# Rescheduled weight preparation between phases, reordered first products of the next phase, and a PSUM home for the next norm's sum of squares

A Trainium2 kernel in Tile, reviewed for correctness before it was run.

## The reference

~~~python
import math
import jax, jax.numpy as jnp
from jax import lax
import numpy as np
D_MODEL = 1024
BATCH = 1
SEQ = 512
DEPTH = 1
N_HEADS = 8
HEAD_DIM = 64
ATT_WIDTH = N_HEADS * HEAD_DIM
PATTERNS = ((128, 1), (512, 4), (2048, 16))
SSM_GROUPS = 16
SSM_GROUP_CH = 16
SSM_WIDTH = SSM_GROUPS * SSM_GROUP_CH
SSM_STATE = 64
D_FF = 2048
CONV_W = 3
IN_WIDTH = 3 * ATT_WIDTH + SSM_WIDTH + 2 * D_MODEL
EPS = 1e-6
NEG_INF = -1e30
def _rmsnorm(x, g):
    x32 = x.astype(jnp.float32)
    y = x32 * lax.rsqrt(jnp.mean(x32 * x32, axis=-1, keepdims=True) + EPS)
    return y.astype(x.dtype) * g
def _modulate(x, g, shift, scale):
    return _rmsnorm(x, g) * (1 + scale[:, None, :]) + shift[:, None, :]
def _alibi_slopes():
    return np.array([2.0 ** (-8.0 * (h + 1) / N_HEADS) for h in range(N_HEADS)], dtype=np.float32)
def _dilated_window_attention(q, k, v, slopes, window, dilation):
    b, s, h, hd = q.shape
    w = window // dilation
    L = s // dilation
    nb = -(-L // w)
    Lp = nb * w
    X = b * dilation
    def to_sub(t):
        t = t.reshape(b, L, dilation, h, hd).transpose(0, 2, 3, 1, 4)
        return t.reshape(X, h, L, hd)
    qs, ks, vs = to_sub(q), to_sub(k), to_sub(v)
    qb = jnp.pad(qs, ((0, 0), (0, 0), (0, Lp - L), (0, 0))).reshape(X, h, nb, w, hd)
    kp = jnp.pad(ks, ((0, 0), (0, 0), (w, Lp - L), (0, 0)))
    vp = jnp.pad(vs, ((0, 0), (0, 0), (w, Lp - L), (0, 0)))
    kb = jnp.concatenate([kp[:, :, :Lp].reshape(X, h, nb, w, hd),
                          kp[:, :, w:].reshape(X, h, nb, w, hd)], axis=3)
    vb = jnp.concatenate([vp[:, :, :Lp].reshape(X, h, nb, w, hd),
                          vp[:, :, w:].reshape(X, h, nb, w, hd)], axis=3)
    a_idx = np.arange(w)[:, None]
    j_idx = np.arange(2 * w)[None, :]
    dist = (w + a_idx - j_idx).astype(np.float32)
    kpos = np.arange(nb)[:, None, None] * w - w + j_idx[None]
    valid = (dist[None] >= 0) & (dist[None] <= w) & (kpos >= 0)
    bias = -(slopes[:, None, None] * dilation) * dist[None]
    scale = HEAD_DIM ** -0.5
    sc = jnp.einsum('xhnqd,xhnkd->xhnqk', qb, kb).astype(jnp.float32) * scale
    sc = jnp.where(valid, sc + bias[:, None], NEG_INF)
    m = jnp.max(sc, axis=-1, keepdims=True)
    p = jnp.exp(sc - m)
    den = jnp.sum(p, axis=-1, keepdims=True)
    o = jnp.einsum('xhnqk,xhnkd->xhnqd', p, vb.astype(jnp.float32)) / den
    lse = (m + jnp.log(den))[..., 0]
    o = o.reshape(X, h, Lp, hd)[:, :, :L].reshape(b, dilation, h, L, hd)
    o = o.transpose(0, 3, 1, 2, 4).reshape(b, s, h, hd)
    lse = lse.reshape(X, h, Lp)[:, :, :L].reshape(b, dilation, h, L)
    lse = lse.transpose(0, 3, 1, 2).reshape(b, s, h)
    return o, lse
def _s5_branch(u, a_re, a_im, log_dt, b_re, b_im, c_re, c_im, d_skip, w_glu, b_glu):
    f32 = jnp.float32
    bsz, s, _ = u.shape
    lr, li = a_re.astype(f32), a_im.astype(f32)
    dt = jnp.exp(log_dt.astype(f32))[:, None]
    mag = jnp.exp(lr * dt)
    ang = li * dt
    ab_re, ab_im = mag * jnp.cos(ang), mag * jnp.sin(ang)
    nr, ni = ab_re - 1.0, ab_im
    den = lr * lr + li * li
    f_re = (nr * lr + ni * li) / den
    f_im = (ni * lr - nr * li) / den
    br, bi = b_re.astype(f32), b_im.astype(f32)
    bb_re = f_re[..., None] * br - f_im[..., None] * bi
    bb_im = f_re[..., None] * bi + f_im[..., None] * br
    ug = u.astype(f32).reshape(bsz, s, SSM_GROUPS, SSM_GROUP_CH)
    bu_re = jnp.einsum('bsgc,gnc->bsgn', ug, bb_re)
    bu_im = jnp.einsum('bsgc,gnc->bsgn', ug, bb_im)
    a_re_t = jnp.broadcast_to(ab_re, bu_re.shape)
    a_im_t = jnp.broadcast_to(ab_im, bu_re.shape)
    def combine(left, right):
        ar1, ai1, xr1, xi1 = left
        ar2, ai2, xr2, xi2 = right
        return (ar2 * ar1 - ai2 * ai1,
                ar2 * ai1 + ai2 * ar1,
                ar2 * xr1 - ai2 * xi1 + xr2,
                ar2 * xi1 + ai2 * xr1 + xi2)
    _, _, xr, xi = lax.associative_scan(combine, (a_re_t, a_im_t, bu_re, bu_im), axis=1)
    y = (jnp.einsum('bsgn,gcn->bsgc', xr, c_re.astype(f32))
         - jnp.einsum('bsgn,gcn->bsgc', xi, c_im.astype(f32))
         + d_skip.astype(f32).reshape(SSM_GROUPS, SSM_GROUP_CH) * ug)
    y = y.reshape(bsz, s, SSM_WIDTH).astype(u.dtype)
    y = jax.nn.gelu(y)
    return y * jax.nn.sigmoid(y @ w_glu + b_glu)
def _hybrid_mixer(u, w_in, b_gate, a_re, a_im, log_dt, b_re, b_im, c_re, c_im,
                  d_skip, w_glu, b_glu, w_proj_att, w_proj_ssm, w_out):
    bsz, s, _ = u.shape
    proj = u @ w_in
    q, k, v, us, g_att, g_ssm = jnp.split(
        proj, [ATT_WIDTH, 2 * ATT_WIDTH, 3 * ATT_WIDTH, 3 * ATT_WIDTH + SSM_WIDTH,
               3 * ATT_WIDTH + SSM_WIDTH + D_MODEL], axis=-1)
    q = q.reshape(bsz, s, N_HEADS, HEAD_DIM)
    k = k.reshape(bsz, s, N_HEADS, HEAD_DIM)
    v = v.reshape(bsz, s, N_HEADS, HEAD_DIM)
    slopes = _alibi_slopes()
    outs, lses = [], []
    for window, dilation in PATTERNS:
        o, lse = _dilated_window_attention(q, k, v, slopes, window, dilation)
        outs.append(o)
        lses.append(lse)
    wts = jax.nn.softmax(jnp.stack(lses, axis=0), axis=0)
    o_att = jnp.sum(wts[..., None] * jnp.stack(outs, axis=0), axis=0)
    o_att = o_att.reshape(bsz, s, ATT_WIDTH).astype(u.dtype)
    y_att = o_att @ w_proj_att
    y_ssm = _s5_branch(us, a_re, a_im, log_dt, b_re, b_im, c_re, c_im,
                       d_skip, w_glu, b_glu) @ w_proj_ssm
    gb_att, gb_ssm = jnp.split(b_gate, 2, axis=-1)
    merged = jax.nn.sigmoid(g_att + gb_att) * y_att + jax.nn.sigmoid(g_ssm + gb_ssm) * y_ssm
    return merged @ w_out
def _conv_ffn(u, w_up, w_conv, b_conv, w_down):
    s = u.shape[1]
    a, val = jnp.split(u @ w_up, 2, axis=-1)
    ap = jnp.pad(a, ((0, 0), (CONV_W - 1, 0), (0, 0)))
    conv = b_conv
    for j in range(CONV_W):
        conv = conv + w_conv[j] * ap[:, CONV_W - 1 - j:CONV_W - 1 - j + s]
    return (jax.nn.silu(conv) * val) @ w_down
def first_inputs(seed: int = 0) -> dict:
    key = jax.random.key(seed)
    ks = jax.random.split(key, 32)
    f32 = jnp.float32
    L, D, G, N, C = DEPTH, D_MODEL, SSM_GROUPS, SSM_STATE, SSM_GROUP_CH
    nrm = lambda k, shape, sc: jax.random.normal(k, shape, f32) * sc
    inp = {}
    inp["x"] = nrm(ks[0], (BATCH, SEQ, D), 1.0)
    inp["c"] = nrm(ks[1], (BATCH, D), 1.0)
    inp["w_ada"] = nrm(ks[2], (L, D, 6 * D), 0.5 * D ** -0.5)
    inp["b_ada"] = nrm(ks[3], (L, 6 * D), 0.02)
    inp["g_mix"] = 1.0 + nrm(ks[4], (L, D), 0.02)
    inp["w_in"] = nrm(ks[5], (L, D, IN_WIDTH), D ** -0.5)
    inp["b_gate"] = nrm(ks[6], (L, 2 * D), 0.02)
    inp["a_re"] = -0.5 + nrm(ks[7], (L, G, N), 0.01)
    inp["a_im"] = jnp.pi * jnp.arange(N, dtype=f32)[None, None, :] + nrm(ks[8], (L, G, N), 0.01)
    inp["log_dt"] = jax.random.uniform(ks[9], (L, G), f32, math.log(1e-3), math.log(1e-1))
    inp["b_re"] = nrm(ks[10], (L, G, N, C), (2 * C) ** -0.5)
    inp["b_im"] = nrm(ks[11], (L, G, N, C), (2 * C) ** -0.5)
    inp["c_re"] = nrm(ks[12], (L, G, C, N), (2 * N) ** -0.5)
    inp["c_im"] = nrm(ks[13], (L, G, C, N), (2 * N) ** -0.5)
    inp["d_skip"] = nrm(ks[14], (L, SSM_WIDTH), 1.0)
    inp["w_glu"] = nrm(ks[15], (L, SSM_WIDTH, SSM_WIDTH), SSM_WIDTH ** -0.5)
    inp["b_glu"] = nrm(ks[16], (L, SSM_WIDTH), 0.02)
    inp["w_proj_att"] = nrm(ks[17], (L, ATT_WIDTH, D), ATT_WIDTH ** -0.5)
    inp["w_proj_ssm"] = nrm(ks[18], (L, SSM_WIDTH, D), SSM_WIDTH ** -0.5)
    inp["w_out"] = nrm(ks[19], (L, D, D), D ** -0.5)
    inp["g_ffn"] = 1.0 + nrm(ks[20], (L, D), 0.02)
    inp["w_up"] = nrm(ks[21], (L, D, 2 * D_FF), D ** -0.5)
    inp["w_conv"] = nrm(ks[22], (L, CONV_W, D_FF), CONV_W ** -0.5)
    inp["b_conv"] = nrm(ks[23], (L, D_FF), 0.02)
    inp["w_down"] = nrm(ks[24], (L, D_FF, D), D_FF ** -0.5)
    inp["g_final"] = 1.0 + nrm(ks[25], (D,), 0.02)
    return inp
def first_block(x, c, w_ada, b_ada, g_mix, w_in, b_gate, a_re, a_im, log_dt, b_re, b_im,
              c_re, c_im, d_skip, w_glu, b_glu, w_proj_att, w_proj_ssm, w_out,
              g_ffn, w_up, w_conv, b_conv, w_down, g_final):
    h = x
    c_act = jax.nn.silu(c)
    for l in range(DEPTH):
        mod = c_act @ w_ada[l] + b_ada[l]
        sh1, sc1, gt1, sh2, sc2, gt2 = jnp.split(mod, 6, axis=-1)
        u = _modulate(h, g_mix[l], sh1, sc1)
        h = h + gt1[:, None, :] * _hybrid_mixer(
            u, w_in[l], b_gate[l], a_re[l], a_im[l], log_dt[l], b_re[l], b_im[l],
            c_re[l], c_im[l], d_skip[l], w_glu[l], b_glu[l],
            w_proj_att[l], w_proj_ssm[l], w_out[l])
        u = _modulate(h, g_ffn[l], sh2, sc2)
        h = h + gt2[:, None, :] * _conv_ffn(u, w_up[l], w_conv[l], b_conv[l], w_down[l])
    return _rmsnorm(h, g_final)
DEPTH_2 = 2
MIX_WIDTH = D_MODEL
ATTN_HEADS = 8
ATTN_HEAD_DIM = 64
ATTN_DIM = ATTN_HEADS * ATTN_HEAD_DIM
CONV_DIM = D_MODEL // 4
CONV_WIDTH = 3
POOL_WINDOWS = (2, 4, 8, 16)
N_POOL_GROUPS = len(POOL_WINDOWS)
POOL_DIM = D_MODEL // 4
POOL_GD = POOL_DIM // N_POOL_GROUPS
D_FF_2 = 2816
Q_BLOCK = 128
RMS_EPS = 1e-6
SPLIT_SIZES = (ATTN_DIM, ATTN_DIM, ATTN_DIM, CONV_DIM, CONV_DIM, CONV_DIM, POOL_DIM)
IN_PROJ_WIDTH = sum(SPLIT_SIZES)
SPLIT_POINTS = tuple(int(v) for v in np.cumsum(SPLIT_SIZES)[:-1])
def _rmsnorm_2(x, g):
    x32 = x.astype(jnp.float32)
    y = x32 * lax.rsqrt(jnp.mean(x32 * x32, axis=-1, keepdims=True) + RMS_EPS)
    return (y * g.astype(jnp.float32)).astype(x.dtype)
def _swiglu(h, w_gate, w_up, w_down):
    return (jax.nn.silu(h @ w_gate) * (h @ w_up)) @ w_down
def _stick_breaking_attention(q, k, v):
    B, S, H, dh = q.shape
    nb = S // Q_BLOCK
    scale = 1.0 / math.sqrt(dh)
    kh = k.transpose(0, 2, 1, 3)
    vh = v.transpose(0, 2, 1, 3)
    q_blocks = q.transpose(0, 2, 1, 3).reshape(B, H, nb, Q_BLOCK, dh).transpose(2, 0, 1, 3, 4)
    k_pos = jnp.arange(S)
    def block(args):
        q_blk, start = args
        q_pos = start + jnp.arange(Q_BLOCK)
        z = jnp.einsum('bhqd,bhkd->bhqk', q_blk, kh).astype(jnp.float32) * scale
        mask = k_pos[None, :] < q_pos[:, None]
        log_keep = jnp.where(mask, jax.nn.log_sigmoid(-z), 0.0)
        between = lax.cumsum(log_keep, axis=3, reverse=True) - log_keep
        a = jnp.where(mask, jnp.exp(jax.nn.log_sigmoid(z) + between), 0.0)
        return jnp.einsum('bhqk,bhkd->bhqd', a.astype(vh.dtype), vh)
    out = lax.map(block, (q_blocks, jnp.arange(nb) * Q_BLOCK))
    return out.transpose(1, 0, 3, 2, 4).reshape(B, S, H * dh)
def _short_conv(gate_b, gate_c, h, conv_w):
    S = h.shape[1]
    u = gate_c * h
    u_pad = jnp.pad(u, ((0, 0), (CONV_WIDTH - 1, 0), (0, 0)))
    y = conv_w[0] * u_pad[:, 0:S] + conv_w[1] * u_pad[:, 1:S + 1] + conv_w[2] * u_pad[:, 2:S + 2]
    return gate_b * y
def _multiscale_pool(p, pool_w, pool_scale):
    B, S, C = p.shape
    p32 = p.astype(jnp.float32).reshape(B, S, N_POOL_GROUPS, POOL_GD)
    cs0 = jnp.pad(jnp.cumsum(p32, axis=1), ((0, 0), (1, 0), (0, 0), (0, 0)))
    count_base = jnp.arange(1, S + 1, dtype=jnp.float32)
    outs = []
    for gi, w in enumerate(POOL_WINDOWS):
        lagged = jnp.pad(cs0[:, :S + 1 - w, gi], ((0, 0), (w - 1, 0), (0, 0)))
        mean = (cs0[:, 1:, gi] - lagged) / jnp.minimum(count_base, w)[None, :, None]
        outs.append(mean - p32[:, :, gi])
    d = jnp.stack(outs, axis=2).astype(p.dtype)
    y = jnp.einsum('bsgc,gcd->bsgd', d, pool_w).reshape(B, S, C)
    return y * pool_scale
def _mixer(h, w_in, conv_w, pool_w, pool_scale, w_out):
    B, S, _ = h.shape
    proj = h @ w_in
    q, k, v, gate_b, gate_c, conv_h, pool_in = jnp.split(proj, SPLIT_POINTS, axis=-1)
    q = q.reshape(B, S, ATTN_HEADS, ATTN_HEAD_DIM)
    k = k.reshape(B, S, ATTN_HEADS, ATTN_HEAD_DIM)
    v = v.reshape(B, S, ATTN_HEADS, ATTN_HEAD_DIM)
    attn = _stick_breaking_attention(q, k, v)
    conv = _short_conv(gate_b, gate_c, conv_h, conv_w)
    pool = _multiscale_pool(pool_in, pool_w, pool_scale)
    return jnp.concatenate([attn, conv, pool], axis=-1) @ w_out
def second_inputs(seed: int = 0) -> dict:
    key = jax.random.key(seed)
    ks = jax.random.split(key, 11)
    f32 = jnp.float32
    x = jax.random.normal(ks[0], (BATCH, SEQ, D_MODEL), f32)
    norm_g = 1.0 + 0.05 * jax.random.normal(ks[1], (DEPTH_2, 6, D_MODEL), f32)
    ffn_w_gate = jax.random.normal(ks[2], (DEPTH_2, 2, D_MODEL, D_FF_2), f32) * D_MODEL ** -0.5
    ffn_w_up = jax.random.normal(ks[3], (DEPTH_2, 2, D_MODEL, D_FF_2), f32) * D_MODEL ** -0.5
    ffn_w_down = jax.random.normal(ks[4], (DEPTH_2, 2, D_FF_2, D_MODEL), f32) * D_FF_2 ** -0.5
    w_in = jax.random.normal(ks[5], (DEPTH_2, D_MODEL, IN_PROJ_WIDTH), f32) * D_MODEL ** -0.5
    conv_w = jax.random.normal(ks[6], (DEPTH_2, CONV_WIDTH, CONV_DIM), f32) * CONV_WIDTH ** -0.5
    pool_w = jax.random.normal(ks[7], (DEPTH_2, N_POOL_GROUPS, POOL_GD, POOL_GD), f32) * POOL_GD ** -0.5
    pool_scale = 1.0 + 0.05 * jax.random.normal(ks[8], (DEPTH_2, POOL_DIM), f32)
    w_out = jax.random.normal(ks[9], (DEPTH_2, MIX_WIDTH, D_MODEL), f32) * MIX_WIDTH ** -0.5
    return {"x": x, "norm_g": norm_g, "ffn_w_gate": ffn_w_gate, "ffn_w_up": ffn_w_up,
            "ffn_w_down": ffn_w_down, "w_in": w_in, "conv_w": conv_w, "pool_w": pool_w,
            "pool_scale": pool_scale, "w_out": w_out}
def second_block(x, norm_g, ffn_w_gate, ffn_w_up, ffn_w_down, w_in, conv_w, pool_w, pool_scale, w_out):
    for l in range(DEPTH_2):
        g = norm_g[l]
        f = _swiglu(_rmsnorm_2(x, g[0]), ffn_w_gate[l, 0], ffn_w_up[l, 0], ffn_w_down[l, 0])
        x = x + 0.5 * _rmsnorm_2(f, g[1])
        m = _mixer(_rmsnorm_2(x, g[2]), w_in[l], conv_w[l], pool_w[l], pool_scale[l], w_out[l])
        x = x + _rmsnorm_2(m, g[3])
        f = _swiglu(_rmsnorm_2(x, g[4]), ffn_w_gate[l, 1], ffn_w_up[l, 1], ffn_w_down[l, 1])
        x = x + 0.5 * _rmsnorm_2(f, g[5])
    return x
def setup_inputs(seed=0):
    out = dict(first_inputs(seed))
    for name, value in second_inputs(seed + 1).items():
        if name != "x":
            out[name + "_2"] = value
    return out
def reference(
    x, c, w_ada, b_ada, g_mix, w_in, b_gate, a_re, a_im, log_dt, b_re, b_im, c_re, c_im, d_skip,
    w_glu, b_glu, w_proj_att, w_proj_ssm, w_out, g_ffn, w_up, w_conv, b_conv, w_down, g_final,
    norm_g_2, ffn_w_gate_2, ffn_w_up_2, ffn_w_down_2, w_in_2, conv_w_2, pool_w_2, pool_scale_2,
    w_out_2,
):
    x = first_block(
        x, c, w_ada, b_ada, g_mix, w_in, b_gate, a_re, a_im, log_dt, b_re, b_im, c_re, c_im,
        d_skip, w_glu, b_glu, w_proj_att, w_proj_ssm, w_out, g_ffn, w_up, w_conv, b_conv,
        w_down, g_final,
    )
    return second_block(
        x, norm_g_2, ffn_w_gate_2, ffn_w_up_2, ffn_w_down_2, w_in_2, conv_w_2, pool_w_2,
        pool_scale_2, w_out_2,
    )
_drawn_inputs = setup_inputs
def setup_inputs(seed=0):
    import zlib
    import numpy as np
    out = dict(_drawn_inputs(seed))
    spreads = {}
    factors = {'g_mix': 8.0,
     'b_gate': 8.0,
     'a_re': 64.0,
     'a_im': 60.408,
     'log_dt': 64.0,
     'b_re': 64.0,
     'b_im': 64.0,
     'c_re': 64.0,
     'c_im': 64.0,
     'b_glu': 8.0,
     'g_ffn': 6.137,
     'b_conv': 8.0}
    for name, (base, spread) in spreads.items():
        noise = np.random.default_rng([zlib.crc32(name.encode()), seed]).standard_normal(out[name].shape)
        drawn = base * np.exp(spread * noise) if base else spread * noise
        out[name] = __import__('jax').numpy.asarray(drawn.astype(out[name].dtype))
    for name, factor in factors.items():
        out[name] = (out[name] * factor).astype(out[name].dtype)
    return out
~~~

## The kernel before

This version passed the check below.

Parts that the change does not touch are left out, as marked.

~~~python
from contextlib import ExitStack
import concourse.bass as bass
import concourse.tile as tile
from concourse import mybir
from concourse._compat import with_exitstack
F32 = mybir.dt.float32
F32R = mybir.dt.float32r
AF = mybir.ActivationFunctionType
ALU = mybir.AluOpType
AX = mybir.AxisListType
P = 128
S = 512
D = 1024
KT = D // P
NFF2 = 22
EPS = 1e-6
HALVES = ((0, 256), (256, 512))
_COLS = (("ident", P), ("more", 64), ("ones", P), ("mask", P), ("count", 32), ("bada", 48), ("gmix", 8),
         ("gffn", 8), ("gfin", 8), ("bgate", 16), ("are", 16), ("aim", 16), ("ldt", 16), ("sign", 2), ("dskip", 2),
         ("bglu", 2), ("wconv", 48), ("bconv", 16), ("norm2", 96), ("conv2", 12), ("ps2", 4))
COL = {}
for _name, _n in _COLS:
    COL[_name] = slice(sum(c.stop - c.start for c in COL.values()),
                       sum(c.stop - c.start for c in COL.values()) + _n)
N_COL = sum(n for _, n in _COLS)
class Core:
    def __init__(self, ctx, tc, a):
# ... lines 28 to 30 left out
        sb = lambda name, bufs: ctx.enter_context(tc.tile_pool(name=name, bufs=bufs))
# ... lines 32 to 40 left out
        ps = lambda name, bufs: ctx.enter_context(
            tc.tile_pool(name=name, bufs=bufs, space=bass.MemoryType.PSUM))
# ... lines 43 to 45 left out
        self.dram = ctx.enter_context(
            tc.tile_pool(name="dram", bufs=1, space=bass.MemoryType.DRAM))
        nc = self.nc
        cst = self.const.tile([P, N_COL], F32, name="cst")
# ... lines 50 to 53 left out
        eps = self.const.tile([P, 1], F32, name="eps")
        nc.vector.memset(eps, EPS)
        self.eps = eps
        zero = self.const.tile([P, 1], F32, name="zero")
# ... lines 58 to 60 left out
    def warm(self):
        t = self.sm.tile([P, 1], F32, tag="warm", name=self.uid("warm"), bufs=1)
        self.nc.scalar.activation(t, self.eps, AF.Sqrt)
    def uid(self, s):
        self.n += 1
        return f"{s}{self.n}"
    def mm_bank(self):
        return self.pmm.tile([P, S], F32, tag="mm", name=self.uid("mm"))
    def tmp(self, name="t"):
        return self.t.tile([P, S], F32, tag="t", name=self.uid(name))
    def gt(self, name="g", dt=F32R):
        return self.g.tile([P, S], dt, tag="g", name=self.uid(name))
    def rt_tile(self, name, dt=F32R):
        return self.xres.tile([P, S], dt, tag="xres", name=self.uid(name))
    def xt(self, name="x", dt=F32R):
        return self.xs.tile([P, S], dt, tag="xs", name=self.uid(name))
# ... lines 77 to 79 left out
    def split_scaled(self, hi, lo, raw, scale):
        self.nc.scalar.activation(hi, raw, AF.Copy, scale=scale)
        self.nc.vector.scalar_tensor_tensor(lo, raw, scale, hi.bitcast(F32), ALU.mult, ALU.subtract)
    def mm3(self, out, wh, wl, xh, xl, start, stop, **kw):
        mm = self.nc.tensor.matmul
        mm(out, wh, xh, start=start, stop=False, **kw)
        mm(out, wh, xl, start=False, stop=False, **kw)
        mm(out, wl, xh, start=False, stop=stop, **kw)
    def accumulate(self, ps, ent, hi, lo, cs=slice(0, S), first=True, last=True):
        for j, (wh, wl) in enumerate(ent):
            self.mm3(ps, wh, wl, hi[j][:, cs], lo[j][:, cs], first and j == 0,
                     last and j == len(ent) - 1, skip_group_check=True)
    def project(self, key, hi, lo, ahead=True):
        ps = self.mm_bank()
        self.accumulate(ps, self.w.take(key, ahead), hi, lo)
        self.w.free()
        return ps
    def project_out(self, units, hi, lo, out, first, order=None):
# ... lines 98 to 107 left out
        for m in range(whole):
# ... lines 109 to 115 left out
            if m == whole - 2:
                out.warm()
        last = range(whole, KT)
        banks = {(m, h): self.mm_bank() for h in range(2) for m in last}
        ents = {}
        def run(m, h, j0, j1):
# ... lines 122 to 138 left out
        else:
            for m in last:
                ents[m] = take(m, 0)
        norm = Norm(self, out.ss)
        for m in last:
            if n_units > 1:
                run(m, 0, lead, lead + 4)
# ... lines 146 to 148 left out
            out.evac(m, banks[m, 0], *HALVES[0])
        todo = [(m, j) for m in last for j in range(lead, nk)]
        done = 0
        def rest(to):
            nonlocal done
            for m, j in todo[done:to]:
                run(m, 1, j, j + 1)
                if j + 1 == nk or j + 1 in cuts:
                    self.w.free()
                if j + 1 == nk:
                    out.evac(m, banks[m, 1], *HALVES[1])
            done = max(done, to)
        rest(2)
        if n_units == 1:
            norm.base(0)
        rest(4)
        norm.total(0)
        norm.root(0)
        rest(8)
        norm.spread(0)
        self.w.prepare(self.nc.gpsimd)
        out.scale(0, 0, norm.ps)
        out.shift(0, 0)
        out.scale(1, 0, norm.ps)
        out.apply(0, 0)
        out.shift(1, 0)
        out.scale(2, 0, norm.ps)
        out.apply(1, 0)
        out.shift(2, 0)
        rest(len(todo))
        if not first:
            self.leave(out, norm)
            return
        first.step(0, 0)
        seq = [(h, i) for h in range(2) for i in range(KT)]
        ahead = lambda n: out.scale(*seq[n][::-1], norm.ps) if n < len(seq) else None
        ahead(3)
        for n in range(2, len(seq) + 1):
            ahead(n + 2)
            if n < len(seq):
                out.apply(*seq[n][::-1])
            if n + 1 < len(seq):
                out.shift(*seq[n + 1][::-1])
            if n == len(seq) - 1:
                self.w.prepare(halves=True)
            first.step(*seq[n - 1])
            if n == 2:
                if n_units == 1:
                    norm.base(1)
                norm.total(1)
            if n == 3:
                norm.root(1)
            if n == 5:
                norm.spread(1)
            if n == first.ready:
                self.w.prepare()
        self.w.prepare(halves=True)
    def leave(self, out, norm):
        norm.total(1)
        for i in range(3, KT):
            out.scale(i, 0, norm.ps)
            if i < KT - 1:
                out.apply(i - 1, 0)
        norm.root(1)
        out.apply(KT - 2, 0)
        out.apply(KT - 1, 0)
        norm.spread(1)
        for i in range(KT):
            out.scale(i, 1, norm.ps)
# ... lines 218 to 220 left out
class Weights:
    def __init__(self, k, keys, slots=4, ahead=3):
        self.k, self.keys, self.slots, self.ahead = k, keys, slots, ahead
        self.loaded = self.ready = self.taken = self.freed = 0
        self.raw, self.ent = {}, {}
    def source(self, key):
        a = self.k.a[key[0]]
        idx, cut = (key[1:-1], key[-1]) if isinstance(key[-1], slice) else (key[1:], None)
        for i in idx:
            a = a[i]
        return a if cut is None else a[:, cut]
    def load(self):
        if self.loaded < min(self.ready + self.ahead, len(self.keys)):
            src = self.source(self.keys[self.loaded])
            raw = self.k.wraw.tile([P, src.shape[1], src.shape[2]], F32, tag="wraw", name=self.k.uid("wr"))
            self.k.nc.sync.dma_start(out=raw, in_=src)
            self.raw[self.loaded] = raw
            self.loaded += 1
    def prepare(self, engine=None, halves=False):
        j = self.ready
        if j >= min(self.freed + self.slots, len(self.keys)):
            return False
        if j == self.loaded:
            self.load()
        raw = self.raw.pop(j)
        hi = self.k.whi.tile(list(raw.shape), F32R, tag="whi", name=self.k.uid("wh"))
        lo = self.k.wlo.tile(list(raw.shape), F32R, tag="wlo", name=self.k.uid("wl"))
        V, G, n = self.k.nc.vector, self.k.nc.gpsimd, raw.shape[1]
        parts = ((V, 0, n // 2), (G, n // 2, n)) if halves else ((engine or V, 0, n),)
        for e, a, b in parts:
            self.k.nc.scalar.copy(hi[:, a:b], raw[:, a:b])
            e.tensor_tensor(lo[:, a:b], raw[:, a:b], hi[:, a:b].bitcast(F32), ALU.subtract)
        self.ent[j] = [(hi[:, i], lo[:, i]) for i in range(raw.shape[1])]
        self.ready += 1
        for _ in range(self.ahead):
            self.load()
        return True
    def take(self, key, ahead=True):
        assert key == self.keys[self.taken], (key, self.keys[self.taken])
        while (ahead or self.ready <= self.taken) and self.prepare():
            pass
        ent = self.ent.pop(self.taken)
        self.taken += 1
        return ent
    def free(self, n=1):
        self.freed += n
class First:
    ready = None
    def __init__(self, k, keys, hi, lo):
        self.k, self.keys, self.hi, self.lo = k, keys, hi, lo
        self.banks = None
    def step(self, h, i):
        k = self.k
        if self.banks is None:
            self.ents = [k.w.take(key, False) for key in self.keys]
            self.banks = [k.mm_bank() for _ in self.keys]
        cs = slice(*HALVES[h])
        xh, xl = self.hi[i][:, cs], self.lo[i][:, cs]
        mm = lambda ps, w, x, a, b: k.nc.tensor.matmul(ps[:, cs], w, x, start=a, stop=b, skip_group_check=True)
        units, end = list(zip(self.banks, self.ents)), i == KT - 1
        for n, (ps, ent) in enumerate(units):
            mm(ps, ent[i][0], xh, i == 0, False)
            if n + 1 < len(units):
                mm(ps, ent[i][1], xh, False, False)
        for n, (ps, ent) in enumerate(units):
            last = n + 1 == len(units)
            mm(ps, ent[i][0], xl, False, end and not last)
            if last:
                mm(ps, ent[i][1], xh, False, end)
            if h == 1 and end:
                k.w.free()
class Norm:
    def __init__(self, k, ss, rt=None):
        self.k, self.ss = k, ss
        self.cols = k.pav.tile([P, S], F32, tag="av", name=k.uid("n"))
        self.rt = rt or k.sm.tile([P, 4], F32, tag="rt", name=k.uid("rt"))
        self.ps = None
    def _sum(self, h, src, start, stop):
        for j in (2 * h, 2 * h + 1):
            self.k.nc.tensor.matmul(self.cols[:, j:j + 1], src[:, j * P:(j + 1) * P], self.k.ones[:, 0:1],
                                    start=start and j == 0, stop=stop, skip_group_check=True)
    def base(self, h, whole=False):
        self._sum(h, self.ss.acc, True, whole)
    def total(self, h):
        self._sum(h, self.ss.sq, False, True)
    def root(self, *hs):
        k, nc = self.k, self.k.nc
        if self.ps is None:
            self.ps = k.pz.tile([P, S], F32, tag="z", name=k.uid("r"))
            self.dg = k.tmp("dg")
        js = slice(2 * hs[0], 2 * hs[-1] + 2)
        nc.scalar.activation(self.rt[:, js], self.cols[:, js], AF.Sqrt, scale=1.0 / D, bias=k.eps)
# ... lines 313 to 315 left out
    def spread(self, h):
        cs = slice(*HALVES[h])
        self.k.nc.tensor.matmul(self.ps[:, cs], self.k.ones, self.dg[:, cs], start=True, stop=True,
                                skip_group_check=True)
    def whole(self):
        k, nc = self.k, self.k.nc
        for h in range(2):
            self.base(h, True)
        nc.scalar.activation(self.rt, self.cols[:, :4], AF.Sqrt, scale=1.0 / D, bias=k.eps)
        nc.vector.reciprocal(self.rt, self.rt)
        self.ps = k.pz.tile([P, S], F32, tag="z", name=k.uid("r"))
        self.dg = k.tmp("dg")
        for j in range(4):
            engine = nc.gpsimd if j % 2 else nc.vector
            engine.tensor_scalar(self.dg[:, j * P:(j + 1) * P], k.ident, self.rt[:, j:j + 1], 0.0, ALU.mult,
                                 ALU.add)
        for h in range(2):
            self.spread(h)
        return self.ps
class SumSq:
    def __init__(self, k, tile=None):
        self.k, self.tile = k, tile or k.tmp
        self.acc = k.t.tile([P, S], F32, tag="acc", name=k.uid("acc"), bufs=2)
        self.seen = set()
        self.sq = None
    def add(self, src, c0=0, c1=S, last=False, engine=None, square=None):
        k = self.k
        engine = engine or k.nc.gpsimd
        square = square or (lambda out: k.nc.scalar.activation(out, src, AF.Square))
        if not self.seen & {(0, S), (c0, c1)}:
            self.seen.add((c0, c1))
            square(self.acc[:, c0:c1])
            return
        if last and self.sq is not None:
            sq = self.sq
        else:
            sq = self.tile("sq")
        square(sq[:, c0:c1])
        if last:
            self.sq = sq
        else:
            engine.tensor_tensor(self.acc[:, c0:c1], self.acc[:, c0:c1], sq[:, c0:c1], ALU.add)
class Stage:
    def __init__(self, k):
        self.k = k
        self.hi = [k.xt("xh") for _ in range(KT)]
        self.lo = [k.xt("xl") for _ in range(KT)]
        self.R = k.const.tile([P, S], F32, tag="R", name=k.uid("R"))
        self.ss = SumSq(k)
    def tile(self, X, i, gain, c0, c1, engine):
        cs = slice(c0, c1)
        self.k.split_scaled(self.hi[i][:, cs], self.lo[i][:, cs], X[i][:, cs], gain(i))
        self.ss.add(X[i][:, cs], c0, c1, engine=engine)
    def sums(self):
        self.rt = self.k.sm.tile([P, 4], F32, tag="rts", name=self.k.uid("rts"))
        self.norm = Norm(self.k, self.ss, self.rt)
        for h in range(2):
            self.norm.base(h, True)
        self.norm.root(0, 1)
    def spread(self):
        for h in range(2):
            self.norm.spread(h)
        self.k.nc.scalar.copy(self.R, self.norm.ps)
class Modulation:
    def __init__(self, k, vec):
        self.k, self.vec = k, vec
        self.cact = k.const.tile([P, D], F32, name="cact")
        self.acc = k.const.tile([P, 48, 2], F32, name="macc")
        self.out = {}
    def start(self):
        k = self.k
        self.row = [k.tmp("c") for _ in range(2)]
        for n, r in enumerate(self.row):
            k.nc.sync.dma_start(out=r[0:1], in_=k.a["c"][n:n + 1])
    def act(self):
        k = self.k
        for n, r in enumerate(self.row):
            ps = k.pz.tile([P, S], F32, tag="z", name=k.uid("c"))
            k.nc.tensor.matmul(ps, k.ones[0:1], r[0:1], start=True, stop=True)
            k.nc.scalar.activation(self.cact[:, n * S:(n + 1) * S], ps, AF.Silu)
    def load(self, chunk, m):
# ... lines 397 to 401 left out
    def sums(self, chunk, m, raw):
        for n, r in enumerate(raw):
            self.k.nc.vector.tensor_tensor_reduce(
                r, r, self.cact[:, n * S:(n + 1) * S], 1.0, 0.0, ALU.mult, ALU.add,
                accum_out=self.acc[:, chunk * KT + m, n:n + 1])
    def column(self, out, chunk, m, base):
        a = self.acc[:, chunk * KT + m]
        self.k.nc.vector.scalar_tensor_tensor(out, a[:, 0:1], base, a[:, 1:2], ALU.add, ALU.add)
    def fetch(self, *tiles):
        self.next = [(t, self.load(*t)) for t in tiles]
    def step(self):
        for (chunk, m), raw in self.next:
            self.sums(chunk, m, raw)
            if m == KT - 1:
                k = self.k
                out = k.const.tile([P, KT], F32, name=f"mod{chunk}")
                cs = slice(chunk * KT, (chunk + 1) * KT)
                k.nc.vector.tensor_tensor(out, self.acc[:, cs, 0], self.acc[:, cs, 1], ALU.add)
                k.nc.vector.tensor_tensor(out, out, self.vec["bada"][:, cs], ALU.add)
                self.out[chunk] = out
        self.next = []
def one_plus(k, g, sc, name):
    out = k.const.tile([P, KT], F32, name=name)
    k.nc.vector.scalar_tensor_tensor(out, sc, 1.0, g, ALU.add, ALU.mult)
    return out
QPLACE = [(1, 384), (2, 0), (1, 0), (0, 0)]
KPLACE = [(0, 0), (1, 0), (2, 0), (1, 384)]
WIDTH = [512, 512, 256]
PAIR = (slice(0, 64), slice(64, 128))
# ... lines 431 to 456 left out
class Head:
    def __init__(self, k, h, qk, v, out):
        self.k, self.h = k, h
        self.qk = qk
# ... lines 461 to 463 left out
    def bank(self):
        return self.k.pz.tile([P, S], F32, tag="z", name=self.k.uid("z"))
# ... lines 466 to 490 left out
class DilatedHead(Head):
    def __init__(self, k, h, qk, v, out, table, lnc):
        super().__init__(k, h, qk, v, out)
        self.qh, self.ql, self.kh, self.kl = qk
        self.table, self.lnc = table, lnc
    def scores(self):
# ... lines 497 to 499 left out
        st = self.st = k.sm.tile([P, 16], F32, tag="st", name=k.uid("st"))
# ... lines 501 to 520 left out
    def values(self):
# ... lines 522 to 524 left out
        av = k.pav.tile([P, S], F32, tag="av", name=k.uid("av"))
# ... lines 526 to 541 left out
TWO_PI = 6.283185307179586
MAGIC = 12582912.0
L = 8
NCH = S // L
class SsmParams:
    def __init__(self, k, vec):
        self.k = k
        self.t = {n: k.const.tile([P, 16], F32, name=f"s_{n}") for n in (
# ... lines 550 to 593 left out
    def powers(self):
        k, t = self.k, self.t
        G = k.nc.gpsimd
# ... lines 597 to 628 left out
    def scaled(self):
        k, t = self.k, self.t
        G = k.nc.gpsimd
# ... lines 632 to 646 left out
class Rotations:
    def __init__(self, k, params):
        self.k, self.params = k, params
        self.p = params.t["cos"], params.t["sin"]
        self.n = 0
    def square(self):
# ... lines 653 to 655 left out
        c2, s2, x2 = (k.sm.tile([P, 16], F32, tag=f"s_{n}", name=k.uid(n)) for n in ("c2", "s2", "x2"))
# ... lines 657 to 677 left out
    def _double(self, c, s, c2, s2, gs, n):
        G = self.k.nc.gpsimd
# ... lines 680 to 707 left out
class Ssm:
    def __init__(self, k, vec, params, tables):
# ... lines 710 to 712 left out
        self.kd = k.dram.tile([16, 16, 240], F32, name="kd")
# ... lines 714 to 716 left out
    def bank(self, pool=None):
        k = self.k
        if pool is k.pav:
            return k.pav.tile([P, S], F32, tag="av", name=k.uid("sp"))
        return k.pz.tile([P, S], F32, tag="z", name=k.uid("sp"))
# ... lines 722 to 771 left out
    def take(self, m, ps):
# ... lines 773 to 775 left out
        d = k.dram.tile([P, L, NCH], F32, name=f"du{m}")
# ... lines 777 to 779 left out
    def fetch(self, m):
        k = self.k
        U = k.gt("U", F32)[:, :].rearrange("p (g t) -> p g t", g=8)
# ... lines 783 to 821 left out
    def emit(self, h):
# ... lines 823 to 832 left out
        d = self.yd = k.dram.tile([8, P, NCH], F32, name=f"dy{h}")
# ... lines 834 to 841 left out
    def gelu(self, stage):
        k, nc = self.k, self.k.nc
        V, G = nc.vector, nc.gpsimd
# ... lines 845 to 873 left out
def first_half(k, vec, mod, units):
    nc = k.nc
    V, A = nc.vector, nc.scalar
# ... lines 877 to 884 left out
    def load(i):
        for chunk, pool, tag in ((1, k.whi, "whi"), (0, k.wlo, "wlo")):
            if i < KT:
                slabs[chunk, i] = pool.tile([P, D], F32, tag=tag, name=k.uid("wa"))
                nc.sync.dma_start(out=slabs[chunk, i], in_=k.a["wada"][chunk * KT + i])
    def load_v(u):
        wv[u] = k.wraw.tile([P, 2, S], F32, tag="wraw", name=k.uid("wr"))
# ... lines 892 to 912 left out
    b1 = k.const.tile([P, KT], F32, name="b1")
# ... lines 914 to 923 left out
    gain = k.const.tile([P, KT], F32, name="gain1")
    shift = k.const.tile([P, KT], F32, name="shift1")
# ... lines 926 to 961 left out
    ub = [k.pz.tile([P, S], F32, tag="z", name=k.uid("us")), k.pav.tile([P, S], F32, tag="av", name=k.uid("us"))]
# ... lines 963 to 1005 left out
class Queue:
    def __init__(self, k, uh, ul, units):
        self.k, self.uh, self.ul, self.units = k, uh, ul, units
        self.n = 0
        self.qk, self.gates = {}, {}
    def begin(self, ahead=True):
        self.ps = self.k.mm_bank()
        self.ent = self.k.w.take(self.units[self.n], ahead)
    def run(self, a, b):
        self.k.accumulate(self.ps, self.ent[a:b], self.uh[a:], self.ul[a:], slice(0, S), a == 0, b == KT)
    def end(self):
        k = self.k
        k.w.free()
# ... lines 1019 to 1102 left out
GATES = list(range(8, 16)) + list(range(8))
EARLY = 12
# ... lines 1105 to 1117 left out
class Gated:
    def __init__(self, k, X, gate):
        self.k, self.X, self.gate = k, X, gate
        self.ss = SumSq(k)
# ... lines 1122 to 1130 left out
class Mixed(Gated):
    def __init__(self, k, X, mod):
        super().__init__(k, X, mod.out[2])
        self.mod, self.offset = mod, mod.out[3]
# ... lines 1135 to 1156 left out
class Final(Gated):
    def __init__(self, k, X, gate, gain, gnext):
        super().__init__(k, X, gate)
        self.gain, self.gnext = gain, gnext
# ... lines 1161 to 1165 left out
    def apply(self, i, h):
        self.next.tile(self.X, i, self.gnext, *HALVES[h], self.k.nc.gpsimd)
def block1(k, vec, gnext, units, start):
    nc = k.nc
    V = nc.vector
# ... lines 1171 to 1175 left out
    X = []
# ... lines 1177 to 1201 left out
    for m in range(KT):
# ... lines 1203 to 1207 left out
        if m == KT - 2:
            k.w.prepare(nc.gpsimd)
        ps = k.project(("wps", m), sh, sl, m < KT - 2)
        V.tensor_tensor(t, ps, t, ALU.mult)
# ... lines 1212 to 1218 left out
        if m == KT - 2:
            k.w.prepare(nc.gpsimd)
    res = Mixed(k, X, mod)
    up = [("wup", 16 * j + f) for f in range(16) for j in range(2)]
    first = First(k, up[:3], res.uh, res.ul)
    k.project_out(lambda m: [("wo1", m)], mh, ml, res, first)
    banks = first.banks
    gh, gl = [], []
    t = None
    for j in range(32):
        if j == 0:
            banks.append(k.project(up[3], res.uh, res.ul, False))
        f, ps = j // 2, banks[j]
        if j % 2 == 0:
            w = lambda j: vec["wconv"][:, j * 16 + f:j * 16 + f + 1]
            t = k.tmp("cv")
            nc.scalar.activation(t, ps, AF.Identity, scale=w(0), bias=vec["bconv"][:, f:f + 1])
            V.scalar_tensor_tensor(t[:, 1:], ps[:, :S - 1], w(1), t[:, 1:], ALU.mult, ALU.add)
# ... lines 1237 to 1243 left out
            k.split(h, lw, t)
            gh.append(h)
            gl.append(lw)
            if f < KT:
                mod.step()
        if j + 4 < 32:
            banks.append(k.project(up[j + 4], res.uh, res.ul))
    res = Final(k, X, mod.out[5], vec["gfin"], gnext)
    k.project_out(lambda m: [("wd1", m, slice(8 * j, 8 * j + 8)) for j in range(2)], gh, gl, res,
                  start(res.next))
    return X, res.next
class PostNorm:
    def __init__(self, k, X, gain, gnext, out=None):
        self.k, self.X, self.gain, self.gnext, self.out = k, X, gain, gnext, out
        self.ss = SumSq(k)
        self.f = []
        self.next = Stage(k) if gnext else None
        self.quick = ((0, 0), (0, 1), (0, 2)) if gnext else \
            ((0, 0), (0, 6), (0, 7), (1, 0), (1, 3), (1, 5), (1, 7))
    def warm(self):
        self.k.warm()
    def shift(self, i, h):
        pass
    def evac(self, m, ps, c0, c1):
        k = self.k
        if len(self.f) == m:
            self.f.append(k.xt("fs", F32) if m < 4 else k.tmp("fs"))
        ps = ps if c1 - c0 == S else ps[:, :c1 - c0]
        self.ss.add(ps, c0, c1, m == KT - 1)
        k.nc.scalar.activation(self.f[m][:, c0:c1], ps, AF.Copy, scale=self.gain(m))
    def scale(self, i, h, r):
        k, cs = self.k, slice(*HALVES[h])
        f = self.f[i][:, cs]
        k.nc.vector.tensor_tensor(f, f, r[:, cs], ALU.mult)
        if self.next:
            self.add(i, h)
    def add(self, i, h):
        cs = slice(*HALVES[h])
        x = self.X[i][:, cs]
        engine = self.k.nc.vector if (h, i) in self.quick else self.k.nc.gpsimd
        engine.tensor_tensor(x, x, self.f[i][:, cs], ALU.add)
    def apply(self, i, h):
        if self.next:
            engine = self.k.nc.gpsimd if i in (2, 5) else self.k.nc.vector
            self.next.tile(self.X, i, self.gnext, *HALVES[h], engine)
        else:
            cs = slice(*HALVES[h])
            self.add(i, h)
            queue = self.k.nc.scalar if h and i % 2 else self.k.nc.sync
            queue.dma_start(out=self.out[:, i, cs], in_=self.X[i][:, cs])
def ffn2_keys(l, i):
    keys = [(w, l, i, f) for f in range(NFF2) for w in ("wg2", "wu2")]
    return keys + [("wd2", l, i, m, slice(a, b)) for m in range(KT) for a, b in DOWN]
DOWN = ((0, 8), (8, 16), (16, 22))
def ffn2_first(k, l, i):
    return lambda st: First(k, ffn2_keys(l, i)[:3], st.hi, st.lo)
def ffn2(k, l, i, X, st, first, gpost, gnext, start=None, out=None):
    nc = k.nc
    keys = ffn2_keys(l, i)
    banks = first.banks
    gh, gl = [], []
    for j in range(2 * NFF2):
        if j == 0:
            ent = k.w.take(keys[3], False)
            banks.append(k.mm_bank())
            k.accumulate(banks[3], ent[:2], st.hi, st.lo, last=False)
            st.sums()
            k.accumulate(banks[3], ent[2:4], st.hi[2:], st.lo[2:], first=False, last=False)
            st.spread()
            k.accumulate(banks[3], ent[4:], st.hi[4:], st.lo[4:], first=False)
            k.w.free()
        if j % 2 == 0:
            t = k.tmp("ff")
            nc.vector.tensor_tensor(t, banks[j], st.R, ALU.mult)
            nc.scalar.activation(t, t, AF.Silu)
            nc.gpsimd.tensor_tensor(t, t, st.R, ALU.mult)
        else:
            nc.vector.tensor_tensor(t, banks[j], t, ALU.mult)
            h, lw = k.gt("gh"), k.gt("gl")
            k.split(h, lw, t)
            gh.append(h)
            gl.append(lw)
        if j + 4 < 2 * NFF2:
            banks.append(k.project(keys[j + 4], st.hi, st.lo))
    post = PostNorm(k, X, gpost, gnext, out)
    nxt = start(post.next) if start else None
    k.project_out(lambda m: [("wd2", l, i, m, slice(a, b)) for a, b in DOWN], gh, gl, post, nxt)
    return post.next, nxt
class StickHead(Head):
    def scores(self):
        k, nc, rows = self.k, self.k.nc, self.rows
        q, kh, kl = self.qk[self.h % 2], self.qk[2 + self.h % 2], self.qk[4]
        zs = [self.bank() for _ in range(3)]
        mm = nc.tensor.matmul
        kw = dict(skip_group_check=True)
        for qb in (3, 2, 0, 1):
            b, c = QPLACE[qb]
            n = (qb + 1) * P
            z = zs[b][:, c:c + n]
            qs = slice(qb * P, (qb + 1) * P)
            mm(z, q[:, qs], kh[:, :n], start=(qb != 0), stop=False, **kw)
        for qb in (3, 2, 0, 1):
            b, c = QPLACE[qb]
            n = (qb + 1) * P
            mm(zs[b][:, c:c + n], q[rows, qb * P:(qb + 1) * P], kl[rows, :n], start=False, stop=True, **kw)
        self.zs = zs
        for z, c, n in ((zs[0], 384, 1), (zs[1], 256, 2), (zs[2], 128, 1)):
# ... lines 1351 to 1370 left out
    def values(self):
# ... lines 1372 to 1374 left out
        av = k.pav.tile([P, S], F32, tag="av", name=k.uid("av"))
        for kb in range(4):
            b, c = KPLACE[kb]
            cs = slice(c, c + S - kb * P)
            for x in (self.th[b], self.tl[b]):
                k.nc.tensor.matmul(av[:, kb * P:S], self.v[kb][n][:, cols], x[:, cs],
                                   start=kb == 0 and x is self.th[b], stop=kb == 3 and x is self.tl[b],
                                   skip_group_check=True)
        o = k.tmp("o")
# ... lines 1384 to 1386 left out
class Channel:
    def __init__(self, k, key, hi, lo, end):
        self.k, self.key, self.hi, self.lo, self._end = k, key, hi, lo, end
    def begin(self, ahead=True):
        self.ent = self.k.w.take(self.key, ahead)
        self.ps = self.k.mm_bank()
    def run(self, a, b):
        self.k.accumulate(self.ps, self.ent[a:b], self.hi[a:], self.lo[a:], slice(0, S), a == 0,
                          b == len(self.hi))
    def end(self):
        self.k.w.free()
        self._end(self.ps)
# ... lines 1399 to 1402 left out
class ShortConv:
    def __init__(self, k, l, c, st, vec, out, later):
        self.k, self.st, self.out, self.later = k, st, out, later
        self.cw = lambda j: vec["conv2"][:, (l * 3 + j) * 2 + c:(l * 3 + j) * 2 + c + 1]
        part = lambda p, end: Channel(k, ("wi2", l, p + c), st.hi, st.lo, end)
        self.gate, self.conv, self.last = part(10, self.do_gate), part(12, self.do_conv), part(8, self.do_last)
    def do_gate(self, ps):
        self.gc = self.k.gt("gc", F32)
        self.k.nc.vector.tensor_tensor(self.gc, ps, self.st.R, ALU.mult)
    def do_conv(self, ps):
        k, nc, y, cw = self.k, self.k.nc, self.gc, self.cw
        hh = k.tmp("hh")
        nc.vector.tensor_tensor(hh, ps, self.st.R, ALU.mult)
        nc.vector.tensor_tensor(hh, y, hh, ALU.mult)
# ... lines 1417 to 1424 left out
class Pooled:
    def __init__(self, k, l, c, st, vec, out):
        self.k, self.l, self.c, self.st, self.vec, self.out = k, l, c, st, vec, out
        self.input = Channel(k, ("wi2", l, 14 + c), st.hi, st.lo, self.take)
# ... lines 1429 to 1440 left out
    def mean(self):
# ... lines 1442 to 1448 left out
        nc.gpsimd.tensor_tensor(d[:, :16], d[:, :16], cnt, ALU.mult)
        nc.gpsimd.tensor_scalar(d[:, 16:], d[:, 16:], cnt[:, 15:16], 0.0, ALU.mult, ALU.add)
        nc.gpsimd.tensor_tensor(d, d, p, ALU.subtract)
        self.d = d
    def prepare(self):
        self.dh, self.dl = self.k.gt("dh"), self.k.gt("dl")
        self.k.split(self.dh, self.dl, self.d)
        self.map = Channel(self.k, ("pw2", self.l, self.c), [self.dh], [self.dl], self.scale)
    def scale(self, ps):
        col = 2 * self.l + self.c
        self.k.split_scaled(*self.out, ps, self.vec["ps2"][:, col:col + 1])
class FirstValues:
    ready = 5
    def __init__(self, k, l, st):
        self.k, self.l, self.st = k, l, st
        self.ent = []
        self.banks = {}
    def step(self, h, i):
        k, st = self.k, self.st
        if len(self.ent) <= i:
            self.ent += k.w.take(("wv2", self.l, i // 2), False)
        wh, wl = self.ent[i]
        for tt in (2 * h, 2 * h + 1):
            if i == 0:
                self.banks[tt] = k.mm_bank() if h else k.pz.tile([P, S], F32, tag="z", name=k.uid("v"))
            tok = slice(tt * P, (tt + 1) * P)
            k.mm3(self.banks[tt], st.hi[i][:, tok], st.lo[i][:, tok], wh, wl, i == 0, i == KT - 1)
        if h == 1 and i % 2 == 1:
            k.w.free()
    def end(self, tt):
        return split_values(self.k, self.k.gt, self.banks[tt], self.st.rt[:, tt:tt + 1])
FILL = (("q1",), ("k1", "p1"), ("q2", "m0"), ("k2", "g0"), ("q3", "c0"), ("k3", "g1"), ("l0", "m1"), ("c1",))
# ... lines 1481 to 1486 left out
def mixer2(k, l, X, st, first, vec, gpost, gnext, start):
# ... lines 1488 to 1493 left out
    def query_key(hp, which):
        def end(ps):
            t = k.tmp("qk")
            nc.vector.scalar_tensor_tensor(t, ps, (0.125, 1.0)[which], st.R, ALU.mult, ALU.mult)
            later.append(lambda: qk.setdefault(hp, []).extend((split_queries, split_keys)[which](k, t)))
        return Channel(k, ("wi2", l, 4 * which + hp), st.hi, st.lo, end)
    def flush():
        while later:
# ... lines 1502 to 1504 left out
    def unit(name):
# ... lines 1506 to 1508 left out
        return {"p": lambda: pool[i].input, "m": lambda: pool[i].map, "g": lambda: conv[i].gate,
                "c": lambda: conv[i].conv, "l": lambda: conv[i].last}[kind]()
    q0, k0 = unit("q0"), unit("k0")
    q0.begin(False)
    q0.run(0, 2)
    st.sums()
    q0.run(2, 4)
    st.spread()
    q0.run(4, KT)
    v = [first.end(tt) for tt in range(2)]
    q0.end()
    k0.whole()
    flush()
    v += [first.end(tt) for tt in range(2, 4)]
    unit("p0").whole()
    prev = None
    for n in range(8):
# ... lines 1526 to 1534 left out
        u = unit(FILL[n][0])
        u.begin(False)
        k.w.prepare(nc.gpsimd)
        u.run(0, 6)
        if prev:
            prev.values()
        u.run(6, KT)
        u.end()
        if n % 2:
            flush()
        for name in FILL[n][1:]:
            u = unit(name)
            u.begin(False)
            u.run(0, len(u.hi))
            u.end()
        k.w.prepare(nc.gpsimd)
        if n % 2 == 0 and n < 4:
            pool[n // 2].windows()
        if n == 0 or n == 3:
            pool[n // 2].mean()
        if n == 1:
            pool[0].prepare()
        if n == 4:
            pool[1].prepare()
        prev = head
    last = unit("l1")
    last.begin()
    last.run(0, 2)
    prev.turn()
    prev.rest()
    last.run(2, KT)
    last.end()
    flush()
    prev.values()
    post = PostNorm(k, X, gpost, gnext)
    nxt = start(post.next)
    k.project_out(lambda m: [("wo2", l, m)], oh, ol, post, nxt, [6, 7, 0, 1, 2, 4, 5, 3])
    return post.next, nxt
@with_exitstack
def tile_kernel(ctx: ExitStack, tc: tile.TileContext, a, out):
    k = Core(ctx, tc, a)
    vec = k.vec
    keys, units = block1_keys()
    for l in range(2):
        keys += ffn2_keys(l, 0) + mixer2_keys(l) + ffn2_keys(l, 1)
    with tc.manual_schedule():
        k.w = Weights(k, keys)
        half = k.const.tile([P, 96], F32, name="half2")
# ... lines 1583 to 1591 left out
        X, st = block1(k, vec, g(0, 0), units, start)
        first = holder[0]
        for l in range(2):
            st, first = ffn2(k, l, 0, X, st, first, g(l, 1, half), g(l, 2), values(l))
            st, first = mixer2(k, l, X, st, first, vec, g(l, 3), g(l, 4), ffn[l][1])
            st, first = ffn2(k, l, 1, X, st, first, g(l, 5, half), g(1, 0) if l == 0 else None,
                             ffn[1][0] if l == 0 else None, out)
def _tiles(w):
    import numpy as np
    *b, K, N = w.shape
    w = w.reshape(*b, K // P, P, N // P, P)
    nb = len(b)
# ... lines 1604 to 1673 left out
def kernel(**inputs):
# ... lines 1675 to 1679 left out
    aps = {n: nc.dram_tensor(n, v.shape, mybir.dt.from_np(v.dtype), kind="ExternalInput").ap()
           for n, v in arrays.items()}
    out = nc.dram_tensor("out", (P, KT, S), F32, kind="ExternalOutput").ap()
# ... lines 1683 to 1688 left out
~~~

## The change

The change shortens the hand-over from one projection to the next. Weight splitting stops using GpSimd and half-tile pieces around `project_out`, and the third weight unit is now prepared when `First.step` takes it.

~~~diff
--- before.py
+++ after.py
@@ -165,9 +165,8 @@
         norm.total(0)
         norm.root(0)
         rest(8)
         norm.spread(0)
-        self.w.prepare(self.nc.gpsimd)
         out.scale(0, 0, norm.ps)
         out.shift(0, 0)
         out.scale(1, 0, norm.ps)
         out.apply(0, 0)
@@ -189,9 +188,9 @@
                 out.apply(*seq[n][::-1])
             if n + 1 < len(seq):
                 out.shift(*seq[n + 1][::-1])
             if n == len(seq) - 1:
-                self.w.prepare(halves=True)
+                self.w.prepare()
             first.step(*seq[n - 1])
             if n == 2:
                 if n_units == 1:
                     norm.base(1)
@@ -199,11 +198,11 @@
             if n == 3:
                 norm.root(1)
             if n == 5:
                 norm.spread(1)
-            if n == first.ready:
+            if n in first.ready:
                 self.w.prepare()
-        self.w.prepare(halves=True)
+        self.w.prepare()
     def leave(self, out, norm):
         norm.total(1)
         for i in range(3, KT):
             out.scale(i, 0, norm.ps)
@@ -235,22 +234,19 @@
             raw = self.k.wraw.tile([P, src.shape[1], src.shape[2]], F32, tag="wraw", name=self.k.uid("wr"))
             self.k.nc.sync.dma_start(out=raw, in_=src)
             self.raw[self.loaded] = raw
             self.loaded += 1
-    def prepare(self, engine=None, halves=False):
+    def prepare(self, engine=None):
         j = self.ready
         if j >= min(self.freed + self.slots, len(self.keys)):
             return False
         if j == self.loaded:
             self.load()
         raw = self.raw.pop(j)
         hi = self.k.whi.tile(list(raw.shape), F32R, tag="whi", name=self.k.uid("wh"))
         lo = self.k.wlo.tile(list(raw.shape), F32R, tag="wlo", name=self.k.uid("wl"))
-        V, G, n = self.k.nc.vector, self.k.nc.gpsimd, raw.shape[1]
-        parts = ((V, 0, n // 2), (G, n // 2, n)) if halves else ((engine or V, 0, n),)
-        for e, a, b in parts:
-            self.k.nc.scalar.copy(hi[:, a:b], raw[:, a:b])
-            e.tensor_tensor(lo[:, a:b], raw[:, a:b], hi[:, a:b].bitcast(F32), ALU.subtract)
+        self.k.nc.scalar.copy(hi, raw)
+        (engine or self.k.nc.vector).tensor_tensor(lo, raw, hi.bitcast(F32), ALU.subtract)
         self.ent[j] = [(hi[:, i], lo[:, i]) for i in range(raw.shape[1])]
         self.ready += 1
         for _ in range(self.ahead):
             self.load()
@@ -264,9 +260,10 @@
         return ent
     def free(self, n=1):
         self.freed += n
 class First:
-    ready = None
+    ready = ()
+    LATE = 3
     def __init__(self, k, keys, hi, lo):
         self.k, self.keys, self.hi, self.lo = k, keys, hi, lo
         self.banks = None
     def step(self, h, i):
@@ -284,10 +281,11 @@
                 mm(ps, ent[i][1], xh, False, False)
         for n, (ps, ent) in enumerate(units):
             last = n + 1 == len(units)
             mm(ps, ent[i][0], xl, False, end and not last)
-            if last:
-                mm(ps, ent[i][1], xh, False, end)
+            if last and (h or i >= self.LATE):
+                for j in range(0 if not h and i == self.LATE else i, i + 1):
+                    mm(ps, ent[j][1], self.hi[j][:, cs], False, end)
             if h == 1 and end:
                 k.w.free()
 class Norm:
     def __init__(self, k, ss, rt=None):
@@ -332,16 +330,22 @@
         for h in range(2):
             self.spread(h)
         return self.ps
 class SumSq:
-    def __init__(self, k, tile=None):
-        self.k, self.tile = k, tile or k.tmp
-        self.acc = k.t.tile([P, S], F32, tag="acc", name=k.uid("acc"), bufs=2)
+    def __init__(self, k, tile=None, psum=False):
+        self.k, self.tile, self.psum = k, tile or k.tmp, psum
+        self.acc = k.pz.tile([P, S], F32, tag="z", name=k.uid("acc")) if psum else self.home()
         self.seen = set()
         self.sq = None
+    def home(self):
+        return self.k.t.tile([P, S], F32, tag="acc", name=self.k.uid("acc"), bufs=2)
+    def settle(self):
+        if self.psum:
+            ps, self.acc = self.acc, self.home()
+            self.k.nc.scalar.copy(self.acc, ps)
     def add(self, src, c0=0, c1=S, last=False, engine=None, square=None):
         k = self.k
-        engine = engine or k.nc.gpsimd
+        engine = k.nc.vector if self.psum else engine or k.nc.gpsimd
         square = square or (lambda out: k.nc.scalar.activation(out, src, AF.Square))
         if not self.seen & {(0, S), (c0, c1)}:
             self.seen.add((c0, c1))
             square(self.acc[:, c0:c1])
@@ -355,20 +359,21 @@
             self.sq = sq
         else:
             engine.tensor_tensor(self.acc[:, c0:c1], self.acc[:, c0:c1], sq[:, c0:c1], ALU.add)
 class Stage:
-    def __init__(self, k):
+    def __init__(self, k, psum=False):
         self.k = k
         self.hi = [k.xt("xh") for _ in range(KT)]
         self.lo = [k.xt("xl") for _ in range(KT)]
         self.R = k.const.tile([P, S], F32, tag="R", name=k.uid("R"))
-        self.ss = SumSq(k)
+        self.ss = SumSq(k, psum=psum)
     def tile(self, X, i, gain, c0, c1, engine):
         cs = slice(c0, c1)
         self.k.split_scaled(self.hi[i][:, cs], self.lo[i][:, cs], X[i][:, cs], gain(i))
         self.ss.add(X[i][:, cs], c0, c1, engine=engine)
     def sums(self):
         self.rt = self.k.sm.tile([P, 4], F32, tag="rts", name=self.k.uid("rts"))
+        self.ss.settle()
         self.norm = Norm(self.k, self.ss, self.rt)
         for h in range(2):
             self.norm.base(h, True)
         self.norm.root(0, 1)
@@ -1252,13 +1257,13 @@
     k.project_out(lambda m: [("wd1", m, slice(8 * j, 8 * j + 8)) for j in range(2)], gh, gl, res,
                   start(res.next))
     return X, res.next
 class PostNorm:
-    def __init__(self, k, X, gain, gnext, out=None):
+    def __init__(self, k, X, gain, gnext, out=None, psum=False):
         self.k, self.X, self.gain, self.gnext, self.out = k, X, gain, gnext, out
         self.ss = SumSq(k)
         self.f = []
-        self.next = Stage(k) if gnext else None
+        self.next = Stage(k, psum) if gnext else None
         self.quick = ((0, 0), (0, 1), (0, 2)) if gnext else \
             ((0, 0), (0, 6), (0, 7), (1, 0), (1, 3), (1, 5), (1, 7))
     def warm(self):
         self.k.warm()
@@ -1324,9 +1329,9 @@
             gh.append(h)
             gl.append(lw)
         if j + 4 < 2 * NFF2:
             banks.append(k.project(keys[j + 4], st.hi, st.lo))
-    post = PostNorm(k, X, gpost, gnext, out)
+    post = PostNorm(k, X, gpost, gnext, out, psum=i == 1)
     nxt = start(post.next) if start else None
     k.project_out(lambda m: [("wd2", l, i, m, slice(a, b)) for a, b in DOWN], gh, gl, post, nxt)
     return post.next, nxt
 class StickHead(Head):
@@ -1457,9 +1462,9 @@
     def scale(self, ps):
         col = 2 * self.l + self.c
         self.k.split_scaled(*self.out, ps, self.vec["ps2"][:, col:col + 1])
 class FirstValues:
-    ready = 5
+    ready = (3, 5)
     def __init__(self, k, l, st):
         self.k, self.l, self.st = k, l, st
         self.ent = []
         self.banks = {}
@@ -1565,9 +1570,9 @@
     last.run(2, KT)
     last.end()
     flush()
     prev.values()
-    post = PostNorm(k, X, gpost, gnext)
+    post = PostNorm(k, X, gpost, gnext, psum=True)
     nxt = start(post.next)
     k.project_out(lambda m: [("wo2", l, m)], oh, ol, post, nxt, [6, 7, 0, 1, 2, 4, 5, 3])
     return post.next, nxt
 @with_exitstack
~~~

## The check

The check is the build for the chip, then a run in the instruction-level simulator with its race detector on. The run must end, and the outputs must be finite and agree with the reference within bounds. The ways it can end:

A. it passes
B. a data race: two accesses to the same memory (SBUF, PSUM or DRAM) that nothing orders, a PSUM bank conflict among them
C. a semaphore race: a wait that different increments can meet, or an increment or clear that is not ordered with a wait and can change what the wait sees
D. deadlock or hang: instructions wait on each other for ever, whether the build finds the cycle, the simulator stops, or the run times out
E. NaN or inf turns up in an output or on the way
F. wrong values: finite, but they differ from the reference by more than the check allows
G. a read of memory that was never written or still holds another tile's data, or an access out of bounds
H. the build refuses the kernel: no space, an operand or instruction that the hardware rules do not allow, or a check of the builder such as low-precision accumulation
I. the chip stops the program with an error

## The review, before the run

**PSUM accumulator, bank count.** This is the riskiest part, because `SumSq` now takes a `"z"` bank that lives across a phase boundary. The pool sizes are in lines not shown. `StickHead.scores` holds three `z` banks, `ffn2` needs four `mm` banks open before `R` exists, and `av` needs at least one. Eight banks therefore force 4 + 3 + 1.

- With `psum=True`, the live `z` tiles are the norm's `ps` in `project_out` (spread(0) to the last `out.scale`), the accumulator (first `apply` to `settle`), and the new stage's `ps` from `st.spread()`. That is at most three even if all overlapped, and really two at a time.
- The tight case is `FirstValues`, which takes two `z` banks beside the norm's `ps`. It follows only `ffn2(k, l, 0, ...)`, where `psum=i == 1` is False, so no fourth bank is asked for.
- The last head's `z` banks have no visible use after `prev.values()`, which precedes `PostNorm(..., psum=True)`.

**PSUM accumulator, access rules.**

- GpSimd may not touch PSUM. `engine = k.nc.vector if self.psum else engine or k.nc.gpsimd` overrides the engine that `PostNorm.apply` passes for i in (2, 5).
- The add has one PSUM input and one SBUF input (`sq` from `k.tmp`), with fp32 output. The Trainium skill's PSUM page allows one PSUM tensor input and requires 4-byte writes, and both hold.
- ScalarE squares into columns 256:512 while VectorE may still add into 0:256 of the same bank. Both are accesses of one tile, which Tile serialises by bank. The norm's `ps` already relies on this when `spread(1)` follows reads of half 0.
- `Norm._sum` needs an SBUF stationary operand. `self.ss.settle()` runs before `Norm(...)` and `base`, and rebinds `self.acc` to an SBUF tile. The right-hand side of `ps, self.acc = self.acc, self.home()` is evaluated first, so `ps` is the old bank.
- Both halves are written by then: `apply` covers all 16 (h, i) pairs, and the first per half is a plain Square.
- The SBUF `acc` tag has two slots. First writes alternate between the post-norm and the settled stage, as before, so at most two are live.

**Deferred products in `First.step`.** For h = 0, steps 0 to 2 skip the third unit's low product. Step 3 issues `range(0, 4)`, and steps 4 to 7 issue one each. For h = 1 the range is `(i, i + 1)`. Every j appears once per half.

- The xl product of the last unit has stop False. At i = 7 the low product carries `end`, so the group closes.
- The start for h = 1 clears the bank's written bits, but half 0 is complete by then and its data stays.
- `self.hi[j][:, cs]` uses the current half, and all four tiles are written before step 3.
- Weights are freed only at h == 1 and the end, so deferral cannot outlive a slot.

**Weight slots.** `prepare` refuses when `j >= freed + 4`. `rest(len(todo))` frees every output unit before `first.step(0, 0)`, so with base units freed, the takes of base to base+2 all succeed.

- `First`: at n = 15, base+3 < base+4 passes. After the loop three units are free and base+4 passes.
- `FirstValues`: `take` covers units 0 and 1 at the latest, n = 3 prepares unit 2 (used in step 4 at n = 5), and n = 5 prepares unit 3 (used at n = 7). Four slots hold four units. By n = 15 three are freed, so the next prepare is legal.
- A missed prepare is harmless, since `take` prepares on demand.
- Raw buffers stay bounded by `ready + ahead`.
- Each new wait points to work traced earlier, so no cycle forms in the fixed order.

**Interfaces.** `n in first.ready` meets tuples in both visible classes. `hi.bitcast(F32)` now acts on a whole tile, as `split_scaled(*self.out, ...)` appears to do already. The visible `halves=True` calls are all removed.

**Numerics.** Only the order of fp32 additions in one bank changes, and the ScalarE copy is fp32 to fp32.

**Least trust:** the `z` bank lifetime across phases, because the pool size and `turn`/`rest` are not shown.

Chances: A 0.89, B 0.02, C 0.01, D 0.03, E 0.005, F 0.015, G 0.01, H 0.015, I 0.005.

Forecast: A

## The result

The version passed the check. It also gave the right result on a Trainium2 chip.

## Why

The version passed and was right on the chip. No run with a part left out is shown, so the slips below are reasoned from the code and marked not run.

**Bank count.** The visible code fixes the pool sizes.
- `ffn2` has four `mm` banks open before `R` exists: three from `First` plus `banks[3]`.
- `StickHead.scores` takes three `z` banks, and `Norm` takes one `av` bank.
- Each tile is [128, 512] fp32, which is one 2 KiB bank. Eight banks give 4 + 3 + 1.

A stage with `psum=True` puts at most three tiles in `z`: the post-norm's `ps`, the accumulator and the stage norm's `ps`. The guard is `psum=i == 1` in `ffn2`, which leaves the stage that feeds `FirstValues` in SBUF.

With `psum=True` there, the `z` tiles in order of first write would be `norm.ps` at `norm.spread(0)`, the accumulator at `out.apply(0, 0)`, then two `FirstValues` banks in `first.step(0, 0)`.
- In code order, that fourth request comes first. `norm.spread(1)`, the last reads of `norm.ps` and `settle` all come later.
- The TensorE instruction would wait for a slot whose release needs a later TensorE instruction, so the slots would deadlock. Not run.

**Engine and operand rules.** `PostNorm.apply` passes GpSimd for tiles 2 and 5. `engine = k.nc.vector if self.psum else engine or k.nc.gpsimd` overrides it for the running sum. The add reads one PSUM operand (`self.acc`) and one SBUF operand (`sq`), which the PSUM page of the Trainium skill permits. Without the override, GpSimd would have a PSUM operand, which that page says the compiler refuses. Not run.

**Move back to SBUF.** `self.ss.settle()` stands before `self.norm.base(h, True)`, and `base` reads `self.ss.acc` only when called. The column sums therefore take the SBUF copy as their stationary operand. With `settle` after `base`, TensorE would be given a PSUM operand, and it has no PSUM read path. Not run.

`ps, self.acc = self.acc, self.home()` keeps the old bank as the source of the copy. All sixteen `apply` calls are traced in `project_out` before `ffn2` calls `st.sums()`, so both halves are complete.

**Deferred products.** For half 0 the low-weight products of the third unit come as j = 0 to 3 at step 3, then 4, 5, 6 and 7. That is eight in all, each with `self.hi[j][:, cs]`. Half 1 keeps one per step. The group starts at step 0 with the high product and closes at step 7 on the low product, which carries `end`.

Starting the range at `i` in step 3 as well would drop j = 0 to 2 for the first 256 tokens. The result would stay finite and lose only part of the low-order correction. Whether the check would notice is not known; not run.

**Weight slots.** `First` frees its three units only at h = 1, i = 7, after every deferred read.
- At `n == 15` the test is base+3 < base+4. After the loop it is base+4 < base+7.
- `FirstValues` gets unit 2 by n = 3 and uses it at n = 5. It gets unit 3 by n = 5 and uses it at n = 7.
- A refused or missing `prepare` only moves the work into `take`.

**Not settled.** Nothing shown gives the margin to the error bound, or whether the change is faster.

## On a chip

The simulator run, with its race detector on, reported no PSUM bank conflict between ScalarE's first square of each half and VectorE's adds, which now share one bank, but it does not show whether they ever meet on silicon; the Trainium skill's PSUM page says that such a collision raises an error and can corrupt data even at different columns. Here the chip run gave the right result, which agrees with the two being ordered because they access one tile. How often that run was repeated is not shown.

## The review in hindsight

The forecast was right. The deciding step was the bank count for the accumulator: "It follows only `ffn2(k, l, 0, ...)`, where `psum=i == 1` is False, so no fourth bank is asked for." That closes the tightest visible place where the new `z` tile could have stalled TensorE.

The count of deferred products ("Every j appears once per half") and the evaluation order in `settle` closed two of the places where wrong numbers or a bad operand could have come in.

There is one small flaw. The review names the `z` pool as least trusted "because the pool size and `turn`/`rest` are not shown", yet its own sum, "Eight banks therefore force 4 + 3 + 1", had already fixed that size from visible code. What remained open were lines not shown, those of `turn` and `rest` among them.

## What to carry to other kernels

When a running value moves from SBUF to PSUM, list every tile of that PSUM tag in order of first write and check which later instruction frees each slot, above all on the engine that would wait. Then check each engine that touches the value: GpSimd and DMA cannot, a VectorE instruction may take at most one PSUM tensor input, and a matmul operand must be copied back to SBUF first. When products of an accumulation group are deferred, write out the indices issued at each step, and check that each occurs once, that the last one closes the group, and that the weights are freed only afterwards.
